# A change to a kernel

A Trainium2 kernel in raw Bass. Each change is traced through the code before it is run; then its result is given, and at the end why.

## The inputs

From the reference program:

~~~python
D_MODEL = 1024
BATCH = 1
SEQ = 256
DEPTH = 2
GRID_W = 64
CTX_LEN = 256
N_MIXERS = 3
NORM_EPS = 1e-6
CHUNK = 64
GLA_HEADS = 4
GLA_KEY = D_MODEL // 2
GLA_VAL = D_MODEL
GLA_DK = GLA_KEY // GLA_HEADS
GLA_DV = GLA_VAL // GLA_HEADS
GLA_RANK = 16
GLA_GATE_NORM = 16.0
GLA_IN = 2 * GLA_KEY + 2 * GLA_VAL + 2 * GLA_RANK
RW_HEAD = 64
RW_HEADS = D_MODEL // RW_HEAD
RW_DECAY_LORA = 64
RW_A_LORA = 64
RW_G_LORA = 160
RW_GN_EPS = 64e-5
MB_INNER = 2 * D_MODEL
MB_HEADDIM = 64
MB_HEADS = MB_INNER // MB_HEADDIM
MB_GROUPS = 4
MB_HPG = MB_HEADS // MB_GROUPS
MB_STATE = 128
MB_BC = MB_GROUPS * MB_STATE
MB_CONV_W = 5
MB_CONV_CH = MB_INNER + 2 * MB_BC
MB_IN = 2 * MB_INNER + 2 * MB_BC + 2 * MB_HEADS
D_FF = 2816
N_EXPERTS = 8
TOP_K = 2
D_FF_EXPERT = 3584
N_GLA = len(range(0, DEPTH, N_MIXERS))
N_RWKV = len(range(1, DEPTH, N_MIXERS))
N_MAMBA = len(range(2, DEPTH, N_MIXERS))
N_DENSE = len(range(0, DEPTH, 2))
N_MOE = len(range(1, DEPTH, 2))
~~~

The reference program's inputs, by name, type and shape:

~~~text
x: float32 [1, 256, 1024]
c: float32 [1, 1024]
ctx: float32 [1, 256, 1024]
c_ctx: float32 [1024]
mod_w: float32 [2, 1024, 6144]
mod_b: float32 [2, 6144]
norm_g: float32 [2, 4, 1024]
gla_w_in: float32 [1, 1024, 3104]
gla_w_g2: float32 [1, 2, 16, 512]
gla_b_g: float32 [1, 2, 512]
gla_norm_g: float32 [1, 256]
gla_w_out: float32 [1, 1024, 1024]
rw_mu: float32 [1, 6, 1024]
rw_w_rkv: float32 [1, 3, 1024, 1024]
rw_w_o: float32 [1, 1024, 1024]
rw_w0: float32 [1, 2, 1024]
rw_w1: float32 [1, 2, 1024, 64]
rw_w2: float32 [1, 2, 64, 1024]
rw_a0: float32 [1, 2, 1024]
rw_a1: float32 [1, 2, 1024, 64]
rw_a2: float32 [1, 2, 64, 1024]
rw_g1: float32 [1, 1024, 160]
rw_g2: float32 [1, 160, 1024]
rw_k_k: float32 [1, 1024]
rw_k_a: float32 [1, 1024]
rw_r_k: float32 [1, 16, 64]
rw_ln_g: float32 [1, 1024]
rw_ln_b: float32 [1, 1024]
mb_w_in: float32 [0, 1024, 5184]
mb_conv_w: float32 [0, 5, 3072]
mb_conv_b: float32 [0, 3072]
mb_dt_bias: float32 [0, 2, 32]
mb_a_log: float32 [0, 2, 32]
mb_d: float32 [0, 32]
mb_norm_g: float32 [0, 2048]
mb_w_out: float32 [0, 2048, 1024]
ff_w_gu: float32 [1, 1024, 5632]
ff_w_d: float32 [1, 2816, 1024]
moe_router: float32 [1, 1024, 8]
moe_w_gu: float32 [1, 8, 1024, 7168]
moe_w_d: float32 [1, 8, 3584, 1024]
~~~

## The kernel

This version passes the check below. Parts that the changes do not touch are left out, as marked.

~~~python
import concourse.bass as bass
from concourse import mybir
from contextlib import ExitStack
import numpy as np
F32 = mybir.dt.float32
ALU = mybir.AluOpType
ACT = mybir.ActivationFunctionType
AX = mybir.AxisListType
P = 128
D = 1024
KT = D // P
SEG = 256
TOK = 2 * SEG
CH = 64
NCH = TOK // CH
EPS = 1e-6
GH, GDK, GDV, GRANK = 4, 128, 256, 16
# ... lines 18 to 20 left out
RING = 6
SLOT = 2048
# ... lines 23 to 25 left out
VEC = {}
# ... lines 27 to 31 left out
HP = D // P
SC = SEG // CH
GW = 64
GRK = 160
# ... lines 36 to 43 stand in the diff
        def sb(name, cols):
            return ctx.enter_context(nc.sbuf_tensor(name, [P, cols], F32))
# ... lines 46 to 52 stand in the diff
        gain = sb("gain", 2 * 4 * 16)
        csil = sb("csil", 16)
        ident = sb("ident", P)
        ones = sb("ones", P)
        chunk_reset = sb("chunk_reset", TOK)
        masks2 = sb("masks2", 2 * P)
        mask_fwd, mask_bwd = masks2[:, 0:P], masks2[:, P:2 * P]
        sq = sb("sq", 2 * TOK)
# ... lines 61 to 68 stand in the diff
            n = 1
            for d in dims:
                n *= d
            assert off + n <= ARENA, (off, n)
            v = arena[:, off:off + n]
            if len(dims) == 2:
                return v.rearrange("p (a b) -> p a b", a=dims[0])
            if len(dims) == 3:
                return v.rearrange("p (a b c) -> p a b c", a=dims[0], b=dims[1])
            return v
# ... lines 79 to 86 left out
        R = at(12288, KT, TOK)
# ... lines 88 to 133 left out
        for d in range(2):
# ... lines 135 to 140 left out
            last = halves(own[12]) if d == 0 else [v[:, :].rearrange("p (a b) -> p a b", a=HP) for v in (std, rstd)]
# ... lines 142 to 144 left out
            WORK[d]["e3"] = X[:, :, CH * (2 + d):CH * (2 + d) + CH]
            WORK[d]["t"], WORK[d]["kka"] = halves(own[7])
            WORK[d]["V"] = WORK[d]["T"]
            WORK[d]["ST"] = X[:, :, CH * d:CH * d + CH]
# ... lines 149 to 176 stand in the diff
            "sq_ready sq_used std_ready nt_ready h_ready post_done "
            "pj pj_out gla_prep_v gla_prep_s kd_t kd_t_out "
            "att att_out att_m sup snew sinter y_out fn_sq fn_ss fn_std fn_done "
# ... lines 180 to 186 stand in the diff
            return mods[:, c:c + 1]
        def pre_gain(layer, sub, k, sg):
            c = (layer * 4 + 2 * sub) * 16 + 2 * k + (1 - sg)
            return gain[:, c:c + 1]
        def post_gain(layer, sub, k, sg):
            c = (layer * 4 + 2 * sub + 1) * 16 + 2 * k + (1 - sg)
# ... lines 193 to 204 stand in the diff
            return bank[:, 0:SEG].rearrange("p (c t) -> p c t", c=SC)
        def tok_cols(sg):
            return slice(SEG * sg, SEG * sg + SEG)
        pe_s = [sem(f"scan_pe{d}") for d in range(2)]
        dv_s = [sem(f"scan_dve{d}") for d in range(2)]
        ac_s = [sem(f"scan_act{d}") for d in range(2)]
# ... lines 211 to 216 stand in the diff
            return [v[:, :, i * 256:i * 256 + width] for i in range(n)]
        chunks, frees, first = [], [], {}
        def stream(name, views, said, start, step):
            first[name] = len(chunks)
# ... lines 221 to 242 left out
        KEY_PJ = [p + 34 for p in PJ1]
        MIX_DONE = [PJ1[sg] + n for sg, ns in enumerate(((1, 18, 42, 50), (1, 18, 42, 50, 58, 60))) for n in ns]
        for sg in range(2):
# ... lines 246 to 252 stand in the diff
            PE_STEPS.append(["NT"] + ["Mrb"] * lat + ["Lak"] + ["Mrk"] * lat + ["Vt", "Bt", "T0", "Kt"]
                            + [x for l in levels for x in [f"X{l}"] + [f"TT{l - 1}"] * (l > 1) + [f"TX{l}"]]
                            + ["W", "TT5", "SA"] + ["y"] * lat + ["U"])
# ... lines 256 to 271 left out
        def slot(cid, k):
            v = ring[:, (cid % RING) * SLOT:(cid % RING + 1) * SLOT]
            return v.rearrange("p (k n) -> p k n", k=k)
        def arrived(eng, cid):
            eng.wait_ge(w_in[cid % RING], 16 * (cid // RING + 1))
        block = ctx.enter_context(nc.Block())
        @block.sync
        def _(sp):
# ... lines 280 to 282 left out
            for n, pack in enumerate(PACKS):
                row = 0
                for name, rows in pack:
# ... lines 286 to 290 left out
                    sp.dma_start(packs[row:row + rows, n, :], v.rearrange("(r c) -> r c", c=P)).then_inc(S["vec_in"], 16)
                    row += rows
            for cid, src in enumerate(chunks):
                if cid >= RING:
                    sp.wait_ge(*frees[cid - RING])
                for lat, name in enumerate(("rw_k1", "rw_o")):
                    if cid == first[name]:
                        for d in range(2):
                            sp.wait_ge(dv_s[d], DVS.before(lat, SC))
                kk, cc = src.shape[1], src.shape[2]
                dst = ring[:, (cid % RING) * SLOT:(cid % RING) * SLOT + kk * cc].rearrange("p (k n) -> p k n", k=kk)
                sp.dma_start(dst, src).then_inc(w_in[cid % RING], 16)
                if cid == RING - 1:
                    sp.wait_ge(S["vec_out"], 3)
                    sp.wait_ge(S["x_t_out"], KT)
                    sp.wait_ge(S["zeroed"], 1)
                    for d in range(2):
# ... lines 308 to 330 stand in the diff
        @block.gpsimd
        def _(pool):
            g = nc.gpsimd
            n = [0]
            def link(ins):
                n[0] += 1
                ins.then_inc(S["p_chain"], 1)
                pool.wait_ge(S["p_chain"], n[0])
            link(g.memset(ident[:, :], 0.0))
            g.affine_select(out=ident[:, :], in_=ident[:, :], compare_op=ALU.not_equal, fill=1.0, base=0,
                            pattern=[[-1, P]], channel_multiplier=1).then_inc(S["consts"], 1)
            g.memset(ones[:, :], 1.0).then_inc(S["consts"], 1)
            link(g.memset(chunk_reset[:, :], 1.0))
            g.memset(chunk_reset[:, ::CH], 0.0).then_inc(S["consts"], 1)
# ... lines 345 to 348 left out
            g.affine_select(out=mask_fwd[:, :], in_=mask_fwd[:, :], compare_op=ALU.is_ge, fill=0.0, base=0,
                            pattern=[[1, P]], channel_multiplier=-1).then_inc(S["consts"], 1)
            g.affine_select(out=mask_bwd[:, :], in_=mask_bwd[:, :], compare_op=ALU.is_ge, fill=0.0, base=0,
                            pattern=[[-1, P]], channel_multiplier=1).then_inc(S["consts"], 1)
            pool.wait_ge(S["consts"], 5)
            link(g.memset(mask_fwd[0:CH, CH:P], 0.0))
            g.memset(mask_bwd[CH:P, 0:CH], 0.0).then_inc(S["consts"], 1)
# ... lines 356 to 359 left out
            for q in range(2):
                rows = slice(CH * q, CH * q + CH)
                def select(v, op, base, mult, pattern):
                    g.affine_select(out=v[rows], in_=v[rows], compare_op=op, fill=0.0, base=base,
                                    pattern=pattern, channel_multiplier=mult).then_inc(S["masks1"], 1)
# ... lines 365 to 387 left out
            for sg in range(2):
# ... lines 389 to 392 left out
                for dst, src in ([(LW1[:, :, CH * d:CH * d + CH], A["rw_w1"][0, d].rearrange("(k p) n -> p k n", p=P)) for d in range(2)]
# ... lines 394 to 397 left out
                    pool.dma_start(dst, src).then_inc(S["rw_small"], 16)
# ... lines 399 to 408 left out
            pool.dma_start(GW2B[0:GRK - P, :], A["rw_g2"][0, P:GRK, :]).then_inc(S["rw_small"], 16)
            pool.wait_ge(S["post_done"], 3 * KT)
            pool.dma_start(RT[:, :, :], A["moe_router"][0].rearrange("(k p) n -> p k n", p=P)).then_inc(S["rt_in"], 16)
# ... lines 412 to 422 stand in the diff
            def norm_stats(n, width):
                for k in range(KT):
# ... lines 425 to 427 left out
            pe.wait_ge(S["consts"], 6)
            pe.wait_ge(S["vec_in"], 16 * sum(len(p) for p in PACKS))
            for n, pack in enumerate(PACKS):
                rows = sum(r for _, r in pack)
                T.transpose(ps[6][:, n * P:n * P + rows], packs[0:rows, n, :], ident[0:rows, 0:rows]).then_inc(S["vec_t"], 1)
# ... lines 433 to 439 left out
            def modulation():
                bank = ps[6]
# ... lines 442 to 608 left out
            def segment(sg):
# ... lines 610 to 626 left out
                if sg:
                    project(first["rw_r1"], mix(sg), SEG, 4)
                    src = mix(sg)
# ... lines 630 to 633 left out
            def scan(lat, i):
                bank = [ps[4 * d:4 * d + 4] for d in range(2)]
# ... lines 636 to 707 left out
            for p in range(HP):
# ... lines 709 to 711 left out
                T.matmul(by_chunk(ps[p % 2]), HEAD_ONES[:, :], U1[:, :, p, :], start=True, stop=True).then_inc(S["b_mm"], 1)
# ... lines 713 to 717 left out
            for p in range(HP):
# ... lines 719 to 723 left out
                if p >= 2:
                    pe.wait_ge(S["o_in"], p - 1)
# ... lines 726 to 728 left out
            pe.wait_ge(S["o_in"], HP)
            for i in range(4):
                arrived(pe, first["rw_o"] + i)
                w = slot(first["rw_o"] + i, KT)
                for j in range(2):
                    b = next_bank()
                    for k in range(KT):
# ... lines 736 to 746 stand in the diff
                        ins = T.transpose(ps[2 * t + q][:, (k % 4) * P:(k % 4) * P + P], H3[:, k, t * P:t * P + P], ident[:, :])
                    ins.then_inc(S["h_tm"], 1)
            pe.wait_ge(S["rt_in"], 16)
# ... lines 750 to 753 left out
            ins.then_inc(S["logits"], 1)
            pe.wait_ge(S["sel"], 1)
            T.matmul(ps[5][:, 0:NE], BEFORE[:, :], SEL[:, 0, :], start=True, stop=True)
            T.matmul(ps[5][:, NE:2 * NE], ones[:, :], SEL[:, 0, :], start=True, stop=False)
            T.matmul(ps[5][:, NE:2 * NE], BEFORE[:, :], SEL[:, 1, :], start=False, stop=True)
            for t in range(2):
                ins = T.matmul(ps[5][:, 2 * NE:3 * NE], ones[:, :], SEL[:, t, :], start=(t == 0), stop=(t == 1))
# ... lines 761 to 829 stand in the diff
                for q in range(2):
                    for k in range(4 * q, 4 * q + 4):
                        ins = T.transpose(ps[2 * t + q][:, (k % 4) * P:(k % 4) * P + P],
                                          X[:, k, SEG + t * P:SEG + t * P + P], ident[:, :])
                    ins.then_inc(S["out_t"], 1)
        @block.scalar
        def _(act):
            C = nc.scalar
            n_link = [0]
            def link(ins):
                n_link[0] += 1
                ins.then_inc(S["s_chain"], 1)
                act.wait_ge(S["s_chain"], n_link[0])
            def norm_stats(n, src, width):
                for k in range(KT):
                    if KT * n + k >= 2:
                        act.wait_ge(S["sq_used"], KT * n + k - 1)
                    C.activation(sq[:, (k % 2) * TOK:(k % 2) * TOK + width], src[:, k, :], ACT.Square).then_inc(S["sq_ready"], 1)
                act.wait_ge(S["sq_used"], KT * n + KT)
                C.activation(std[:, 0:width], ps[7][:, 0:width], ACT.Sqrt, scale=1.0 / D, bias=EPS).then_inc(S["std_ready"], 1)
# ... lines 850 to 857 left out
            for k in range(KT):
                act.wait_ge(S["x_t"], k + 1)
                C.copy(X[:, k, :], ps[k % 6][:, :]).then_inc(S["x_t_out"], 1)
            act.wait_ge(S["vec_out"], 3)
            for n, name in enumerate(("c", "c_ctx")):
                C.activation(csil[:, n::2], vecs[:, VEC[name]:VEC[name] + KT], ACT.Silu).then_inc(S["csil"], 1)
# ... lines 864 to 868 left out
            def empty(dst, func=ACT.Copy, rows=P, width=TOK, **kw):
# ... lines 870 to 872 left out
                src = ps[n % 6][0:rows, 0:width]
                if len(dst.shape) == 3:
                    src = src.rearrange("p (c t) -> p c t", c=SC)
                C.activation(dst, src, func, **kw).then_inc(S["pj_out"], 1)
# ... lines 877 to 881 left out
            def prep(d, between):
# ... lines 883 to 885 left out
                for h in range(GH):
                    col = VEC["gla_b_g"] + GH * d + h
# ... lines 888 to 892 left out
                C.activation(E[:, :, :], E[:, :, :], ACT.Ln, bias=1.0).then_inc(S["gla_prep_s"], 1)
                between(1)
                act.wait_ge(S["gla_prep_v"], 5 * d + 1)
                C.activation(E[:, :, :], LA[:, :, :], ACT.Exp, scale=1.0 / 16).then_inc(S["gla_prep_s"], 1)
                between(2)
                act.wait_ge(S["gla_prep_v"], 5 * d + 2)
                C.activation(E[:, :, :], LA[:, :, :], ACT.Exp, scale=-1.0 / 16).then_inc(S["gla_prep_s"], 1)
                between(3)
                act.wait_ge(S["gla_prep_v"], 5 * d + 4)
                C.activation(E[:, :, :], LA[:, :, :], ACT.Exp, scale=-1.0 / 16).then_inc(S["gla_prep_s"], 1)
# ... lines 903 to 910 left out
            for h in range(GH):
                act.wait_ge(S["sinter"], 2 * (NCH - 1) * (h + 1))
                for vt in range(2):
                    C.copy(Y1[:, 2 * h + vt, :], ps[2 + vt][:, :]).then_inc(S["y_out"], 1)
            act.wait_ge(S["y_out"], 2 * GH)
            for h in range(GH):
                for vt in range(2):
                    if h >= 1:
                        act.wait_ge(S["fn_ss"], 2 * h)
                    C.activation(sq[:, vt * TOK:vt * TOK + TOK], Y1[:, 2 * h + vt, :], ACT.Square).then_inc(S["fn_sq"], 1)
# ... lines 921 to 923 left out
                C.activation(std[:, :], ps[h % 2][:, :], ACT.Sqrt, scale=1.0 / GDV, bias=EPS).then_inc(S["fn_std"], 1)
# ... lines 925 to 931 left out
            for p in range(FT // 2):
                for j in range(2):
# ... lines 934 to 937 left out
                    C.activation(SIL[:, n % 4, :], ps[4 * (p % 2) + j][:, :], ACT.Silu).then_inc(S["ff_sil"], 1)
            act.wait_ge(S["ffd"], FT // 2)
            for k in range(KT):
                C.copy(O2[:, k, :], ps[k][:, :]).then_inc(S["ffd_out"], 1)
# ... lines 942 to 945 left out
            def norm_root(sg, p):
                act.wait_ge(S["kn_max"], HP * sg + p + 1)
                q = slice((p % 2) * TOK, (p % 2) * TOK + SEG)
                C.activation(ntmp[:, q], ntmp[:, q], ACT.Sqrt).then_inc(S["kn_sqrt"], 1)
            def segment(sg):
# ... lines 951 to 953 left out
                for hid, func, base, dst in ((WL, ACT.Tanh, "rw_w0", SG), (AL, ACT.Copy, "rw_a0", AA)):
                    empty(hid[:, :], func, width=SEG)
                    for d in range(2):
                        for p in range(HP):
                            col = VEC[base] + HP * d + p
                            empty(pairs(dst[d], p), ACT.Sigmoid, width=SEG, bias=vecs[:, col:col + 1])
                for p in range(HP):
# ... lines 961 to 964 left out
                    col = VEC["rw_k_k"] + p
                    C.activation(sq[:, (p % 2) * TOK:(p % 2) * TOK + SEG], ps[n % 6][:, 0:SEG], ACT.Square,
                                 scale=vecs[:, col:col + 1]).then_inc(S["k_sq"], 1)
# ... lines 968 to 981 left out
            def before_scan(g):
                for d in range(2):
                    w = WORK[d]
                    act.wait_ge(pre_v[d], 3 * g + 2)
                    C.activation(w["e1"], w["e1"], ACT.Exp, scale=-DECAY).then_inc(pre_s[d], 1)
                    C.activation(w["e3"], w["sum"], ACT.Exp, scale=DECAY).then_inc(pre_s[d], 1)
                    act.wait_ge(pre_s[d], 3 * g + 2)
                    C.activation(w["e2"], w["sum"], ACT.Exp, scale=-DECAY).then_inc(pre_s[d], 1)
            def scan(lat, i):
                def step(d, dst, src, func, scale, need):
                    for c, n in need:
                        act.wait_ge(c.sems[d], c.value(lat, i, n))
                    C.activation(dst, src, func, scale=scale).then_inc(ac_s[d], 1)
# ... lines 995 to 1041 left out
            for p in range(HP):
# ... lines 1043 to 1045 left out
                C.activation(sq[:, (p % 2) * TOK:(p % 2) * TOK + SEG], pairs(YY, p), ACT.Square).then_inc(S["var_sq"], 1)
# ... lines 1047 to 1049 left out
                C.activation(std[:, 0:SEG], ps[4 + p % 2][:, 0:SEG], ACT.Sqrt, scale=1.0 / CH, bias=64e-5).then_inc(S["var_std"], 1)
# ... lines 1051 to 1055 left out
            norm_stats(7, X[:, :, tok_cols(1)], SEG)
            modulate(4, H3, 1, 1, (1,))
            for n in range(4):
                act.wait_ge(S["h_tm"], n + 1)
                C.copy(HTM[:, n // 2, 512 * (n % 2):512 * (n % 2) + 512], ps[n][:, :]).then_inc(S["h_tm_out"], 1)
# ... lines 1061 to 1088 stand in the diff
                C.copy(OT[:, n // 2, 512 * (n % 2):512 * (n % 2) + 512], ps[n][:, :]).then_inc(S["out_c"], 1)
        @block.vector
        def _(dve):
            Vv = nc.vector
            n_link = [0]
            def link(ins):
                n_link[0] += 1
                ins.then_inc(S["v_chain"], 1)
                dve.wait_ge(S["v_chain"], n_link[0])
# ... lines 1098 to 1149 left out
            for d in range(2):
# ... lines 1151 to 1161 left out
                last = CH - 1 if d == 0 else 0
# ... lines 1163 to 1184 left out
            for h in range(GH):
# ... lines 1186 to 1195 left out
                Vv.tensor_tensor(ATT[:, h % 2, :], ATT[:, h % 2, :], ATB[:, :], ALU.add).then_inc(S["att_m"], 1)
# ... lines 1197 to 1269 left out
            def segment(sg):
# ... lines 1271 to 1273 left out
                for j in (1, 4, 2, 3, 0, 5)[:4 + 2 * sg]:
# ... lines 1275 to 1278 left out
                    for k in range(KT):
                        col = VEC["rw_mu"] + KT * j + k
# ... lines 1281 to 1285 left out
            def keys(sg):
                if sg == 0:
                    link(Vv.tensor_scalar(KAM[:, :], vecs[:, VEC["rw_k_a"]:VEC["rw_k_a"] + HP], -1.0, 1.0, ALU.mult, ALU.add))
                for p in range(HP + 1):
# ... lines 1290 to 1295 left out
                    if p >= 1:
# ... lines 1297 to 1303 left out
                        col = VEC["rw_k_k"] + o
# ... lines 1305 to 1325 left out
            def scan(lat, i):
# ... lines 1327 to 1329 left out
                def over(v):
# ... lines 1331 to 1344 left out
                def add(d, dst, a, b, *what):
                    need(d, *what)
                    Vv.tensor_tensor(dst, a, b, ALU.add).then_inc(dv_s[d], 1)
# ... lines 1348 to 1375 left out
                for d in range(2):
                    mult(d, blocks(w[d]["TT"]), blocks(w[d]["NT"]), over2(LM[0][d]), (ACS, "NT"))
                    need(d)
                    Vv.tensor_tensor(w[d]["TT"], over2(ident[:, :], HP), w[d]["TT"], ALU.subtract).then_inc(dv_s[d], 1)
# ... lines 1380 to 1433 left out
            for p in range(HP):
                dve.wait_ge(S["b_mm"], p + 1)
                Vv.tensor_tensor(VT[:, :, p, :], VT[:, :, p, :], bank3(p % 2), ALU.mult).then_inc(S["b_out"], 1)
            for p in range(HP):
                dve.wait_ge(S["mean_mm"], p + 1)
                Vv.scalar_tensor_tensor(YY[:, :, p, :], bank3(2 + p % 2), -1.0 / CH, YY[:, :, p, :],
                                        ALU.mult, ALU.add).then_inc(S["mean_sub"], 1)
            for p in range(HP):
# ... lines 1442 to 1447 left out
                link(Vv.tensor_scalar(y, y, vecs[:, gc:gc + 1], vecs[:, bc:bc + 1], ALU.mult, ALU.add))
                dve.wait_ge(S["b_out"], p + 1)
                link(Vv.tensor_tensor(y, y, VT[:, :, p, :], ALU.add))
                dve.wait_ge(S["gate_mm"], p + 1)
                Vv.tensor_tensor(y, y, bank3(6 + p % 2), ALU.mult).then_inc(S["o_in"], 1)
# ... lines 1453 to 1459 stand in the diff
                other = LOG[:, t, :].unsqueeze(1).to_broadcast([P, NE, NE])
                link(Vv.tensor_tensor(GT[:, t, :, :], other, mine, ALU.is_gt))
                link(Vv.tensor_tensor(EQ[:, t, :, :], other, mine, ALU.is_equal))
                link(Vv.tensor_tensor(EQ[:, t, :, :], EQ[:, t, :, :], TRI[:, :, :], ALU.mult))
                link(Vv.tensor_tensor(GT[:, t, :, :], GT[:, t, :, :], EQ[:, t, :, :], ALU.add))
                link(Vv.reduce_sum(SEL[:, t, :], GT[:, t, :, :], axis=AX.X))
                link(Vv.reduce_max(MX[:, t:t + 1], LOG[:, t, :], axis=AX.X))
            for t in range(2):
                ins = Vv.tensor_scalar(EXL[:, t, :], LOG[:, t, :], MX[:, t:t + 1], None, ALU.subtract)
            ins.then_inc(S["ex_in"], 1)
# ... lines 1470 to 1515 stand in the diff
        "rw_g2", "rw_k_k", "rw_k_a", "rw_r_k", "rw_ln_g", "rw_ln_b", "ff_w_gu", "ff_w_d", "moe_router", "moe_w_gu",
        "moe_w_d"]
# ... lines 1518 to 1529 left out
~~~

## The check

Each version is built for the chip and then run in the instruction-level simulator with its race detector on. The run must end, and the outputs must be finite and agree with the reference within bounds. A version can fail by a data race, a semaphore race, a deadlock, NaN or inf, wrong values, a read of memory that it has not written, or a refusal by the build. The simulator fills memory that was never written with NaN and refuses most reads of bytes that still belong to an earlier tile. The race detector takes semaphore waits and drains, with what follows from them, as order. Queue order serves between TensorE's matmuls and transposes, except in the row-tile case below; on another engine it does not order a compute instruction's write after an earlier compute instruction's read, whatever the distance. It also counts as data races, when nothing orders them, two engines on one PSUM bank and 32-partition quadrant, reads included; two matmuls from different row tiles of one tiling mode into one bank and quadrant; and two Pool instructions in which different Q7 cores both read or both write the same 16 partitions, the cores being counted from each operand's start partition. A wait on an engine's compute instruction covers its earlier compute instructions. Most reads of SBUF or PSUM bytes last written under another tensor's name are refused, padding included.

## Change 1, to the kernel above

~~~diff
--- before.py
+++ after.py
@@ -36,8 +36,15 @@
 DECAY = float(np.exp(-0.5))
 N_MASKS = 2 * (5 + 6 * 2 * 2)
 NE, FE = 8, 3584
-UNITS = FE // 512 * 4 + FE // SEG
-assert UNITS % RING == 0
+CAP = 112
+PARTS = -(-SEG // CAP)
+MORE_ITEMS = (PARTS - 1) * NE
+GCOLS = 896
+GT_N = GCOLS // P
+GROUPS = FE // GCOLS
+GU_UNITS, GU_RING, GU_SLOT = 2 * GROUPS * 4, 8, 2 * GCOLS
+WD_UNITS, WD_RING, WD_SLOT = FE // SEG, 7, 2 * D
+assert GU_UNITS % GU_RING == 0 and WD_UNITS % WD_RING == 0
 def hybrid_backbone(nc, A, out):
     ctx = ExitStack()
     with ctx:
@@ -46,7 +53,9 @@
         def sem(name):
             return ctx.enter_context(nc.semaphore(name))
         X = sb("x_stream", KT * TOK)[:, :].rearrange("p (k t) -> p k t", k=KT)
-        ring = sb("weight_ring", RING * SLOT)
+        ARENA = 32000
+        ring_arena = sb("ring_arena", RING * SLOT + ARENA)
+        ring, arena = ring_arena[:, 0:RING * SLOT], ring_arena[:, RING * SLOT:]
         vecs = sb("vecs", 3 * P)
         mods = sb("mods", 2 * 96)
         totals = sb("totals", NCH)
@@ -61,8 +70,6 @@
         std = sb("std", TOK)
         rstd = sb("rstd", TOK)
         ntmp = sb("ntmp", 2 * TOK)
-        ARENA = 32000
-        arena = sb("arena", ARENA)
         banks = ctx.enter_context(nc.psum_tensor("banks", [P, 8 * 512], F32))
         ps = [banks[:, 512 * i:512 * i + 512] for i in range(8)]
         def at(off, *dims):
@@ -149,28 +156,30 @@
         U1 = at(4096, SC, HP, CH)
         GW2A, GW2B = at(18432, D), at(19456, D)
         O3 = at(20480, KT, SEG)
-        H3 = at(0, KT, SEG)
-        HTM = at(2048, 2, D)
-        XG = at(4096, KT, P)
-        HX = at(5120, FE // P, P)
-        SX = at(8704, 2, 512)
-        HH = at(9728, 2, 512)
-        YS = at(10752, D)
-        PG = at(11776, 2, P)
-        PW = at(12032, 2, P)
-        PWT = at(12288, SEG)
-        YA = at(12544, KT, SEG)
-        RT = at(14592, KT, NE)
-        LOG = at(14656, 2, NE)
-        SEL, CMB, RK0, RK1, EXL = (at(14672 + 16 * n, 2, NE) for n in range(5))
-        GT, EQ = at(14752, 2, NE, NE), at(14880, 2, NE, NE)
-        TRI = at(15008, NE, NE)
-        SLOTS = at(15072, P)
-        BEFORE = at(15200, P)
-        MX = at(15328, 2)
-        MORE = at(15330, 3 * NE)
-        OT = at(15360, 2, D)
-        more_i = at(17408, 2 * NE + 1).bitcast(mybir.dt.int32)
+        H3 = at(2048, KT, SEG)
+        HTM = at(4096, 2, D)
+        XG = at(6144, KT, CAP)
+        HX = at(7040, FE // P, CAP)
+        SX = at(10176, GT_N, CAP)
+        YS = at(10960, D)
+        PG = at(11984, 2, CAP)
+        PW = at(12208, 2, CAP)
+        PWT = at(12432, SEG)
+        YA = at(12688, KT, SEG)
+        RT = at(14736, KT, NE)
+        LOG, SEL, EXL, RK0 = (at(14800 + 16 * n, 2, NE) for n in range(4))
+        CMB, RK = (at(14864 + 16 * PARTS * n, 2, PARTS * NE) for n in range(2))
+        GT, EQ = at(14960, 2, NE, NE), at(15088, 2, NE, NE)
+        TRI = at(15216, NE, NE)
+        SLOTS = at(15280, P)
+        BEFORE = at(15408, P)
+        MX = at(15536, 2)
+        OT = at(15600, 2, D)
+        OVER, BELOW, COUNT = (masks2[:, 16 * n:16 * n + MORE_ITEMS] for n in range(3))
+        EXPERT = masks2[:, 48:48 + MORE_ITEMS].bitcast(mybir.dt.int32)
+        more_i = masks2[:, 64:64 + 2 * MORE_ITEMS + 1].bitcast(mybir.dt.int32)
+        gu_slots = [ring_arena[:, GU_SLOT * i:GU_SLOT * i + GU_SLOT] for i in range(GU_RING)]
+        wd_slots = [arena[:, 17664 + WD_SLOT * i:17664 + WD_SLOT * i + WD_SLOT] for i in range(WD_RING)]
         S = {n: sem(n) for n in (
             "x_in vec_in small_in consts zeroed "
             "ff_mm x_t x_t_out vec_t vec_out csil mod_mm mod_acc mod_part mod_out "
@@ -180,7 +189,7 @@
             "ff_sil ff_hid ffd ffd_out "
             "rw_small mix_ready k_sq kn_mm kn_max kn_sqrt kn_rcp kn_done masks1 "
             "st_zero off_zero u_ready b_mm b_out mean_mm mean_sub var_sq var_mm var_std yn gate_mm o_in "
-            "h_tm h_tm_out rt_in logits ex_in ex_out sel pos route pg xg xg_out sil hh tr tr_out yd_out sc sc_out moe_w "
+            "h_tm h_tm_out rt_in logits ex_in ex_out sel pos route pg xg xg_out sil hh pwt pwt_out yd_out sc sc_out gu_used wd_used "
             "v_chain s_chain p_chain out_t out_c stored").split()}
         def mod(layer, j, k, sg):
             c = 96 * layer + 2 * (8 * j + k) + (1 - sg)
@@ -193,12 +202,12 @@
             return gain[:, c:c + 1]
         def second_items(eng, item):
             eng.wait_ge(S["route"], 1)
-            with eng.Fori(0, NE) as e:
-                over = eng.value_load(more_i[0:1, bass.ds(e, 1)], min_val=0, max_val=1)
-                n = eng.value_load(more_i[0:1, bass.ds(e + NE, 1)], min_val=NE, max_val=2 * NE)
+            with eng.Fori(0, MORE_ITEMS) as x:
+                over = eng.value_load(more_i[0:1, bass.ds(x, 1)], min_val=0, max_val=1)
+                n = eng.value_load(more_i[0:1, bass.ds(x + MORE_ITEMS, 1)], min_val=NE, max_val=NE + MORE_ITEMS)
                 with eng.If(over > 0):
-                    item(e, n)
-            return eng.value_load(more_i[0:1, 2 * NE:2 * NE + 1], min_val=NE, max_val=2 * NE)
+                    item(x, n)
+            return eng.value_load(more_i[0:1, 2 * MORE_ITEMS:2 * MORE_ITEMS + 1], min_val=NE, max_val=NE + MORE_ITEMS)
         def two_banks(b):
             return banks[:, 512 * b:512 * b + 1024].rearrange("p (a b) -> p a b", a=HP)
         def by_chunk(bank):
@@ -211,6 +220,8 @@
         pre_v = [sem(f"pre_dve{d}") for d in range(2)]
         pre_s = [sem(f"pre_act{d}") for d in range(2)]
         w_in = [sem(f"w_in{i}") for i in range(RING)]
+        gu_in = [sem(f"gu_in{i}") for i in range(GU_RING)]
+        wd_in = [sem(f"wd_in{i}") for i in range(WD_RING)]
         N_SMALL = 2
         def cols256(w, n, width=256):
             v = w.rearrange("(k p) n -> p k n", p=P)
@@ -246,7 +257,6 @@
             for n, name in ((1, "k"), (2, "v"), (0, "r"))[:2 + sg]:
                 stream(f"rw_{name}{sg}", cols256(rkv[n], 4), "pj", PJ1[sg] + 34 + 8 * "kvr".index(name), 2)
         stream("rw_o", cols256(A["rw_w_o"][0], 4), "pj", PROJ_END[1], 2)
-        cid_moe = len(chunks)
         levels = range(1, 6)
         PE_STEPS, DV_STEPS, AC_STEPS = [], [], []
         for lat in range(2):
@@ -308,23 +318,24 @@
                         sp.dma_start(W2[16 * d:16 * d + 16, d, :], A["gla_w_g2"][0, d]).then_inc(S["small_in"], 16)
             gu, wd = A["moe_w_gu"][0], A["moe_w_d"][0]
             def expert(e, n):
-                u = 0
-                for j in range(FE // 512):
+                for g in range(GROUPS):
                     for half in range(2):
-                        for kh in range(2):
-                            col = half * FE + 512 * j
-                            src = gu[e, :, col:col + 512].rearrange("(k p) n -> p k n", p=P)[:, 4 * kh:4 * kh + 4, :]
-                            sp.wait_ge(S["moe_w"], UNITS * n + u + 1)
-                            sp.dma_start(slot(cid_moe + u, 4), src).then_inc(w_in[(cid_moe + u) % RING], 16)
-                            u += 1
-                for i in range(FE // SEG):
-                    src = wd[e, SEG * i:SEG * i + SEG, :].rearrange("(k p) n -> p k n", p=P)
-                    sp.wait_ge(S["moe_w"], UNITS * n + u + 1)
-                    sp.dma_start(slot(cid_moe + u, 2), src).then_inc(w_in[(cid_moe + u) % RING], 16)
-                    u += 1
+                        col = half * FE + GCOLS * g
+                        for kp in range(4):
+                            u = 8 * g + 4 * half + kp
+                            src = gu[e, 256 * kp:256 * kp + 256, col:col + GCOLS].rearrange("(k p) n -> p k n", p=P)
+                            sp.wait_ge(S["gu_used"], GU_UNITS * n + u + 1)
+                            sp.dma_start(gu_slots[u % GU_RING].rearrange("p (k n) -> p k n", k=2), src).then_inc(gu_in[u % GU_RING], 16)
+                for u in range(WD_UNITS):
+                    src = wd[e, SEG * u:SEG * u + SEG, :].rearrange("(k p) n -> p k n", p=P)
+                    sp.wait_ge(S["wd_used"], WD_UNITS * n + u + 1)
+                    sp.dma_start(wd_slots[u % WD_RING].rearrange("p (k n) -> p k n", k=2), src).then_inc(wd_in[u % WD_RING], 16)
             with sp.Fori(0, NE) as e:
                 expert(e, e)
-            second_items(sp, expert)
+            def more(x, n):
+                e = sp.value_load(EXPERT[0:1, bass.ds(x, 1)], min_val=0, max_val=NE - 1)
+                expert(e, n)
+            second_items(sp, more)
             sp.wait_ge(S["out_c"], 4)
             sp.dma_start(out[0].rearrange("(t p) d -> p t d", p=P), OT[:, :, :]).then_inc(S["stored"], 16)
             sp.wait_ge(S["stored"], 16)
@@ -412,11 +423,16 @@
             link(g.memset(TRI[:, :, :], 1.0))
             link(g.memset(BEFORE[:, :], 1.0))
             link(g.memset(YA[:, :, :], 0.0))
+            link(g.memset(YS[0:CAP, :], 0.0))
+            link(g.memset(PWT[0:CAP, :], 0.0))
             g.affine_select(out=TRI[:, :, :], in_=TRI[:, :, :], compare_op=ALU.is_gt, fill=0.0, base=0,
                             pattern=[[1, NE], [-1, NE]], channel_multiplier=0).then_inc(S["consts"], 1)
             g.affine_select(out=BEFORE[:, :], in_=BEFORE[:, :], compare_op=ALU.is_gt, fill=0.0, base=0,
                             pattern=[[1, P]], channel_multiplier=-1).then_inc(S["consts"], 1)
             g.iota(SLOTS[:, :], pattern=[[1, P]], base=0, channel_multiplier=0, allow_small_or_imprecise_dtypes=True).then_inc(S["consts"], 1)
+            pool.wait_ge(S["o_in"], HP)
+            pool.wait_ge(S["b_mm"], HP)
+            g.iota(EXPERT, pattern=[[0, PARTS - 1], [1, NE]], base=0, channel_multiplier=0).then_inc(S["consts"], 1)
         @block.tensor
         def _(pe):
             T = nc.tensor
@@ -736,11 +752,13 @@
                         ins = T.matmul(by_chunk(b), w[:, k, j * P:j * P + P], YY[:, :, k, :],
                                        start=(k == 0), stop=(k == KT - 1))
                     ins.then_inc(S["pj"], 1)
+            T.transpose(ps[7][:, 0:P], ident[:, :], ident[:, :]).then_inc(S["gu_used"], GU_RING)
             pe.wait_ge(S["pj_out"], tile[0])
             norm_stats(6, SEG)
             norm_stats(7, SEG)
+            T.transpose(ps[5][:, 0:P], ident[:, :], ident[:, :]).then_inc(S["wd_used"], WD_RING)
             pe.wait_ge(S["h_ready"], 5 * KT)
-            pe.wait_ge(S["consts"], 9)
+            pe.wait_ge(S["consts"], 10)
             for t in range(2):
                 for q in range(2):
                     for k in range(4 * q, 4 * q + 4):
@@ -761,69 +779,65 @@
             ins.then_inc(S["pos"], 1)
             pe.wait_ge(S["h_tm_out"], 4)
             pe.wait_ge(S["route"], 1)
-            T.transpose(ps[7][:, 0:P], ident[:, :], ident[:, :]).then_inc(S["moe_w"], RING)
-            def unit(n, u, k):
-                v = cid_moe + u
-                pe.wait_ge(w_in[v % RING], 16 * (v // RING + 1) + 16 * (UNITS // RING) * n)
-                return slot(v, k)
+            def scatter(n, q):
+                if q < 2:
+                    pe.wait_ge(S["yd_out"], 2 * n)
+                    pe.wait_ge(S["pwt_out"], n)
+                else:
+                    pe.wait_ge(S["sc_out"], 4 * n + q - 1)
+                for k in (2 * q, 2 * q + 1):
+                    ins = T.matmul(ps[4 + q % 2][:, (k % 2) * SEG:(k % 2) * SEG + SEG], YS[0:CAP, k * P:k * P + P],
+                                   PWT[0:CAP, :], start=True, stop=True)
+                ins.then_inc(S["sc"], 1)
             def item(n):
                 pe.wait_ge(S["pg"], 4 * n + 4)
-                for q in range(2):
-                    pe.wait_ge(S["tr_out"], 7 * n)
-                    for k in range(4 * q, 4 * q + 4):
+                pe.wait_ge(S["pwt_out"], n)
+                pe.wait_ge(S["sc_out"], 4 * n)
+                for q in range(4):
+                    for k in (2 * q, 2 * q + 1):
                         for t in range(2):
-                            ins = T.matmul(ps[4 + q][:, (k % 4) * P:(k % 4) * P + P], HTM[:, t, k * P:k * P + P],
+                            ins = T.matmul(ps[4 + q // 2][:, (k % 4) * CAP:(k % 4) * CAP + CAP], HTM[:, t, k * P:k * P + P],
                                            PG[:, t, :], start=(t == 0), stop=(t == 1))
                     ins.then_inc(S["xg"], 1)
-                pe.wait_ge(S["yd_out"], 2 * n)
+                for g in range(GROUPS):
+                    for half in range(2):
+                        pe.wait_ge(S["sil" if half == 0 else "hh"], 2 * GROUPS * n + 2 * g)
+                        for kp in range(4):
+                            u = 8 * g + 4 * half + kp
+                            pe.wait_ge(gu_in[u % GU_RING], 16 * (u // GU_RING + 1) + 16 * (GU_UNITS // GU_RING) * n)
+                            if g == 0 and half == 0:
+                                pe.wait_ge(S["xg_out"], 4 * n + kp + 1)
+                            w = gu_slots[u % GU_RING].rearrange("p (k n) -> p k n", k=2)
+                            for c, kk in [(c, kk) for c in range(GT_N) for kk in range(2)]:
+                                bank = ps[2 * half + c // 4]
+                                for h in range(2):
+                                    ins = T.matmul(bank[CH * h:CH * h + CH, (c % 4) * CAP:(c % 4) * CAP + CAP],
+                                                   w[:, kk, c * P + CH * h:c * P + CH * h + CH], XG[:, 2 * kp + kk, :],
+                                                   start=(kp == 0 and kk == 0 and c % 4 == 0), stop=(kp == 3 and kk == 1),
+                                                   skip_group_check=True)
+                            ins.then_inc(S["gu_used"], 1)
+                    if g == 0:
+                        pe.wait_ge(S["xg_out"], 4 * n + 4)
+                    scatter(n, g)
+                pe.wait_ge(S["sc_out"], 4 * n + 3)
                 for t in range(2):
-                    ins = T.transpose(ps[6][:, t * P:t * P + P], PW[:, t, :], ident[:, :])
-                ins.then_inc(S["xg"], 1)
-                pe.wait_ge(S["xg_out"], 3 * n + 3)
-                pe.wait_ge(S["sc_out"], 4 * n)
-                u = 0
-                def turn(j):
-                    pe.wait_ge(S["hh"], 7 * n + j + 1)
-                    if j >= 2:
-                        pe.wait_ge(S["tr_out"], 7 * n + j - 1)
-                    for q in range(4):
-                        ins = T.transpose(ps[4 + j % 2][:, q * P:q * P + P], HH[:, j % 2, q * P:q * P + P], ident[:, :])
-                    ins.then_inc(S["tr"], 1)
-                for j in range(7):
-                    if j >= 2:
-                        pe.wait_ge(S["hh"], 7 * n + j - 1)
-                    for half in range(2):
-                        for kh in range(2):
-                            w = unit(n, u, 4)
-                            for k in range(4):
-                                kk = 4 * kh + k
-                                ins = T.matmul(ps[2 * (j % 2) + half][:, :], XG[:, kk, :], w[:, k, :],
-                                               start=(kk == 0), stop=(kk == KT - 1))
-                            ins.then_inc(S["moe_w"], 1)
-                            u += 1
-                    if j >= 1:
-                        turn(j - 1)
-                turn(6)
-                for i in range(FE // SEG):
-                    w = unit(n, u, 2)
-                    if i % 2 == 0:
-                        pe.wait_ge(S["tr_out"], 7 * n + i // 2 + 1)
+                    ins = T.transpose(ps[4][0:CAP, t * P:t * P + P], PW[:, t, :], ident[:, :])
+                ins.then_inc(S["pwt"], 1)
+                for u in range(WD_UNITS):
+                    pe.wait_ge(wd_in[u % WD_RING], 16 * (u // WD_RING + 1) + 16 * (WD_UNITS // WD_RING) * n)
+                    pe.wait_ge(S["hh"], 2 * GROUPS * n + 2 * ((2 * u + 1) // GT_N) + 2)
+                    w = wd_slots[u % WD_RING].rearrange("p (k n) -> p k n", k=2)
                     for k in range(2):
                         for h in range(2):
-                            ins = T.matmul(ps[6 + h][:, :], HX[:, 2 * i + k, :], w[:, k, 512 * h:512 * h + 512],
-                                           start=(i == 0 and k == 0), stop=(i == FE // SEG - 1 and k == 1))
-                    ins.then_inc(S["moe_w"], 1)
-                    u += 1
-                pe.wait_ge(S["yd_out"], 2 * n + 2)
-                for k in range(KT):
-                    ins = T.matmul(ps[k // 2][:, (k % 2) * SEG:(k % 2) * SEG + SEG], YS[:, k * P:k * P + P], PWT[:, :],
-                                   start=True, stop=True)
-                    if k % 2:
-                        ins.then_inc(S["sc"], 1)
+                            ins = T.matmul(ps[6 + h][0:CAP, :], HX[:, 2 * u + k, :], w[:, k, 512 * h:512 * h + 512],
+                                           start=(u == 0 and k == 0), stop=(u == WD_UNITS - 1 and k == 1))
+                    ins.then_inc(S["wd_used"], 1)
             with pe.Fori(0, NE) as e:
                 item(e)
-            items = second_items(pe, lambda e, n: item(n))
-            pe.wait_ge(S["sc_out"], 4 * items)
+            items = second_items(pe, lambda x, n: item(n))
+            for q in range(4):
+                scatter(items, q)
+            pe.wait_ge(S["sc_out"], 4 * items + 4)
             norm_stats(8, SEG)
             pe.wait_ge(S["post_done"], 4 * KT)
             for t in range(2):
@@ -1061,28 +1075,24 @@
             act.wait_ge(S["ex_in"], 1)
             C.activation(EXL[:, :, :], EXL[:, :, :], ACT.Exp).then_inc(S["ex_out"], 1)
             def item(n):
-                for q in range(2):
-                    act.wait_ge(S["xg"], 3 * n + q + 1)
-                    C.copy(XG[:, 4 * q:4 * q + 4, :], ps[4 + q][:, :].rearrange("p (a b) -> p a b", a=4)).then_inc(S["xg_out"], 1)
-                act.wait_ge(S["xg"], 3 * n + 3)
-                C.copy(PWT[:, :], ps[6][:, 0:SEG]).then_inc(S["xg_out"], 1)
-                for j in range(8):
-                    if j < 7:
-                        act.wait_ge(S["moe_w"], RING + UNITS * n + 4 * j + 2)
-                        if j >= 2:
-                            act.wait_ge(S["hh"], 7 * n + j - 1)
-                        C.activation(SX[:, j % 2, :], ps[2 * (j % 2)][:, :], ACT.Silu).then_inc(S["sil"], 1)
-                    if j >= 1:
-                        act.wait_ge(S["tr"], 7 * n + j)
-                        C.copy(HX[:, 4 * (j - 1):4 * j, :], ps[4 + (j - 1) % 2][:, :].rearrange("p (a b) -> p a b", a=4))\
-                            .then_inc(S["tr_out"], 1)
-                act.wait_ge(S["moe_w"], RING + UNITS * (n + 1))
+                for q in range(4):
+                    act.wait_ge(S["xg"], 4 * n + q + 1)
+                    C.copy(XG[:, 2 * q:2 * q + 2, :], ps[4 + q // 2][:, (q % 2) * 2 * CAP:(q % 2) * 2 * CAP + 2 * CAP]
+                           .rearrange("p (a b) -> p a b", a=2)).then_inc(S["xg_out"], 1)
+                for g in range(GROUPS):
+                    act.wait_ge(S["gu_used"], GU_RING + GU_UNITS * n + 8 * g + 4)
+                    act.wait_ge(S["hh"], 2 * GROUPS * n + 2 * g)
+                    C.activation(SX[:, 0:4, :], ps[0][:, 0:4 * CAP].rearrange("p (a b) -> p a b", a=4), ACT.Silu).then_inc(S["sil"], 1)
+                    C.activation(SX[:, 4:7, :], ps[1][:, 0:3 * CAP].rearrange("p (a b) -> p a b", a=3), ACT.Silu).then_inc(S["sil"], 1)
+                act.wait_ge(S["pwt"], n + 1)
+                C.copy(PWT[0:CAP, :], ps[4][0:CAP, 0:SEG]).then_inc(S["pwt_out"], 1)
+                act.wait_ge(S["wd_used"], WD_RING + WD_UNITS * (n + 1))
                 for h in range(2):
-                    C.copy(YS[:, 512 * h:512 * h + 512], ps[6 + h][:, :]).then_inc(S["yd_out"], 1)
+                    C.copy(YS[0:CAP, 512 * h:512 * h + 512], ps[6 + h][0:CAP, :]).then_inc(S["yd_out"], 1)
             with act.Fori(0, NE) as e:
                 item(e)
-            items = second_items(act, lambda e, n: item(n))
-            act.wait_ge(S["sc_out"], 4 * items)
+            items = second_items(act, lambda x, n: item(n))
+            act.wait_ge(S["sc_out"], 4 * items + 4)
             norm_stats(8, YA, SEG)
             for n in range(4):
                 act.wait_ge(S["out_t"], n + 1)
@@ -1453,7 +1463,7 @@
             post(6, O3, SEG, 1, 0, (1,))
             normalise(7, 4, X[:, :, tok_cols(1)], SEG)
             dve.wait_ge(S["logits"], 1)
-            dve.wait_ge(S["consts"], 9)
+            dve.wait_ge(S["consts"], 10)
             link(Vv.tensor_copy(LOG[:, :, :], ps[4][:, 0:2 * NE].rearrange("p (a b) -> p a b", a=2)))
             for t in range(2):
                 mine = LOG[:, t, :].unsqueeze(2).to_broadcast([P, NE, NE])
@@ -1470,46 +1480,51 @@
             Vv.tensor_scalar(SEL[:, :, :], SEL[:, :, :], 1.5, None, ALU.is_lt).then_inc(S["sel"], 1)
             dve.wait_ge(S["sel"], 1)
             dve.wait_ge(S["ex_out"], 1)
-            link(Vv.tensor_tensor(CMB[:, :, :], SEL[:, :, :], EXL[:, :, :], ALU.mult))
-            link(Vv.reduce_sum(MX[:, :], CMB[:, :, :], axis=AX.X))
+            link(Vv.tensor_tensor(EXL[:, :, :], SEL[:, :, :], EXL[:, :, :], ALU.mult))
+            link(Vv.reduce_sum(MX[:, :], EXL[:, :, :], axis=AX.X))
             link(Vv.reciprocal(MX[:, :], MX[:, :]))
-            link(Vv.tensor_tensor(CMB[:, :, :], CMB[:, :, :], MX[:, :].unsqueeze(2).to_broadcast([P, 2, NE]), ALU.mult))
+            for q in range(PARTS):
+                link(Vv.tensor_tensor(CMB[:, :, NE * q:NE * q + NE], EXL[:, :, :], MX[:, :].unsqueeze(2).to_broadcast([P, 2, NE]), ALU.mult))
             dve.wait_ge(S["pos"], 1)
             link(Vv.scalar_tensor_tensor(RK0[:, :, :], ps[5][:, 0:2 * NE].rearrange("p (a b) -> p a b", a=2), 1.0,
                                          SEL[:, :, :], ALU.add, ALU.mult))
-            link(Vv.tensor_scalar(RK0[:, :, :], RK0[:, :, :], -1.0, None, ALU.add))
-            link(Vv.tensor_scalar(RK1[:, :, :], RK0[:, :, :], -float(P), None, ALU.add))
-            over, last, tmp = MORE[:, 0:NE], MORE[:, NE:2 * NE], MORE[:, 2 * NE:3 * NE]
-            link(Vv.memset(tmp, 1.0))
-            link(Vv.tensor_scalar(over, ps[5][:, 2 * NE:3 * NE], P + 0.5, None, ALU.is_gt))
-            link(Vv.tensor_tensor_scan(last, tmp, over, float(NE), ALU.mult, ALU.add))
-            link(Vv.tensor_copy(more_i[:, 2 * NE:2 * NE + 1], last[:, NE - 1:NE]))
-            link(Vv.tensor_tensor(tmp, last, over, ALU.subtract))
-            link(Vv.tensor_copy(more_i[:, 0:NE], over))
-            Vv.tensor_copy(more_i[:, NE:2 * NE], tmp).then_inc(S["route"], 1)
+            for q in range(PARTS):
+                link(Vv.tensor_scalar(RK[:, :, NE * q:NE * q + NE], RK0[:, :, :], -1.0 - float(CAP * q), None, ALU.add))
+            for q in range(PARTS - 1):
+                link(Vv.tensor_scalar(OVER[:, NE * q:NE * q + NE], ps[5][:, 2 * NE:3 * NE], CAP * (q + 1) + 0.5, None, ALU.is_gt))
+            link(Vv.memset(BELOW, 1.0))
+            link(Vv.tensor_tensor_scan(COUNT, BELOW, OVER, float(NE), ALU.mult, ALU.add))
+            link(Vv.tensor_copy(more_i[:, 2 * MORE_ITEMS:2 * MORE_ITEMS + 1], COUNT[:, MORE_ITEMS - 1:MORE_ITEMS]))
+            link(Vv.tensor_tensor(BELOW, COUNT, OVER, ALU.subtract))
+            link(Vv.tensor_copy(more_i[:, 0:MORE_ITEMS], OVER))
+            Vv.tensor_copy(more_i[:, MORE_ITEMS:2 * MORE_ITEMS], BELOW).then_inc(S["route"], 1)
             dve.wait_ge(S["route"], 1)
-            def item(part, e, n):
-                rk = (RK0, RK1)[part]
-                dve.wait_ge(S["sc_out"], 4 * n)
-                dve.wait_ge(S["xg"], 3 * n)
+            def add_out(n, q):
+                dve.wait_ge(S["sc"], 4 * n + q + 1)
+                v = YA[:, 2 * q:2 * q + 2, :]
+                Vv.tensor_tensor(v, v, ps[4 + q % 2][:, :].rearrange("p (a b) -> p a b", a=2), ALU.add).then_inc(S["sc_out"], 1)
+            def item(x, n):
+                dve.wait_ge(S["xg"], 4 * n)
+                dve.wait_ge(S["pwt"], n)
                 for t in range(2):
-                    pos = rk[:, t, :][:, bass.ds(e, 1)]
-                    wt = CMB[:, t, :][:, bass.ds(e, 1)]
-                    Vv.tensor_scalar(PG[:, t, :], SLOTS[:, :], pos, None, ALU.is_equal).then_inc(S["pg"], 1)
-                    Vv.tensor_scalar(PW[:, t, :], SLOTS[:, :], pos, wt, ALU.is_equal, ALU.mult).then_inc(S["pg"], 1)
-                for j in range(7):
-                    dve.wait_ge(S["sil"], 7 * n + j + 1)
-                    dve.wait_ge(S["moe_w"], RING + UNITS * n + 4 * j + 4)
-                    if j >= 2:
-                        dve.wait_ge(S["tr"], 7 * n + j - 1)
-                    Vv.tensor_tensor(HH[:, j % 2, :], SX[:, j % 2, :], ps[2 * (j % 2) + 1][:, :], ALU.mult).then_inc(S["hh"], 1)
-                for q in range(4):
-                    dve.wait_ge(S["sc"], 4 * n + q + 1)
-                    v = YA[:, 2 * q:2 * q + 2, :]
-                    Vv.tensor_tensor(v, v, ps[q][:, :].rearrange("p (a b) -> p a b", a=2), ALU.add).then_inc(S["sc_out"], 1)
+                    pos = RK[:, t, :][:, bass.ds(x, 1)]
+                    wt = CMB[:, t, :][:, bass.ds(x, 1)]
+                    Vv.tensor_scalar(PG[:, t, :], SLOTS[:, 0:CAP], pos, None, ALU.is_equal).then_inc(S["pg"], 1)
+                    Vv.tensor_scalar(PW[:, t, :], SLOTS[:, 0:CAP], pos, wt, ALU.is_equal, ALU.mult).then_inc(S["pg"], 1)
+                for g in range(GROUPS):
+                    dve.wait_ge(S["sil"], 2 * GROUPS * n + 2 * g + 2)
+                    dve.wait_ge(S["gu_used"], GU_RING + GU_UNITS * n + 8 * g + 8)
+                    t0 = GT_N * g
+                    Vv.tensor_tensor(HX[:, t0:t0 + 4, :], SX[:, 0:4, :], ps[2][:, 0:4 * CAP].rearrange("p (a b) -> p a b", a=4),
+                                     ALU.mult).then_inc(S["hh"], 1)
+                    Vv.tensor_tensor(HX[:, t0 + 4:t0 + 7, :], SX[:, 4:7, :], ps[3][:, 0:3 * CAP].rearrange("p (a b) -> p a b", a=3),
+                                     ALU.mult).then_inc(S["hh"], 1)
+                    add_out(n, g)
             with dve.Fori(0, NE) as e:
-                item(0, e, e)
-            second_items(dve, lambda e, n: item(1, e, n))
+                item(e, e)
+            items = second_items(dve, item)
+            for q in range(4):
+                add_out(items, q)
             post(8, YA, SEG, 1, 1, (1,))
 _INS = ["x", "c", "ctx", "c_ctx", "mod_w", "mod_b", "norm_g", "gla_w_in", "gla_w_g2", "gla_b_g", "gla_norm_g",
         "gla_w_out", "rw_mu", "rw_w_rkv", "rw_w_o", "rw_w0", "rw_w1", "rw_w2", "rw_a0", "rw_a1", "rw_a2", "rw_g1",
~~~

### Trace

1. The hunks, in order.
 - Constants: CAP=112, PARTS=3, MORE_ITEMS=16, GCOLS=896, GT_N=7, GROUPS=4. GU has 32 units in 8 slots of 1792; WD has 14 units in 7 slots of 2048.
 - `ring` and `arena` become views of one tensor `ring_arena`.
 - The MoE layout is repacked. `OVER, BELOW, COUNT, EXPERT, more_i` move into `masks2`; `gu_slots` and `wd_slots` are new.
 - Semaphores: `moe_w tr tr_out` go; `gu_used wd_used pwt pwt_out gu_in wd_in` come.
 - `second_items` loops over 16 items. SP streams the new units and loads the expert number from `EXPERT`.
 - Pool zeroes `YS` and `PWT` and writes `EXPERT` by iota; `consts` ends at 10.
 - PE: two release transposes (banks 7 and 5), a delayed `scatter` in banks 4/5, gather in banks 4/5 in four parts, gate/up in banks 0-3, down in banks 6/7.
 - ACT: four `XG` copies, two Silu copies per group, then `PWT` and `YS`.
 - DVE: `RK`/`CMB` of three parts, overflow flags, products straight into `HX`, `add_out` per group.

2. Layout. HX 7040+28*112=10176, SX +784=10960, YS +1024=11984, PG 12208, PW 12432, PWT 12688, YA 14736, RT 14800, four 16-wide tiles to 14864, CMB and RK (48 each) to 14960, GT 15088, EQ 15216, TRI 15280, SLOTS 15408, BEFORE 15536, MX 15538, OT 15600..17648. `wd_slots` run 17664..32000, exactly ARENA. `gu_slots` end at 14336 of the joint tensor, which is arena column 2048, where H3 now starts. In `masks2` the last view ends at 64+33=97 of 256. Nothing overlaps among the new views.

3. Do the first weight loads overwrite live data? `gu_used` rises by 8 on a transpose issued after the rw_o matmuls; the Trainium skill's TensorE page says MATMULs complete in program order, so the ring reads are over. `wd_used` rises after `norm_stats(7, SEG)`, whose squares read X after the RWKV `post`; O3 at 20480..22528 should then be consumed. The lines just before ACT's `norm_stats(7, ...)` call are left out, so the exact post gate is not in print. The bank 7 transpose follows the `o_in` HP wait, which covers DVE's last gate read. The bank 5 one follows the `pj_out` wait.

4. Unit counts. SP waits `GU_UNITS * n + u + 1`. At n=0 u=7 needs 8, the initial value; u=8 needs 9, so PE has released unit 0, the same slot; u=31 needs 32, so unit 23 is released. At n=1 u=0 needs 33, which is unit 24, slot 0 again. PE waits `gu_in` for 16*(u//8+1)+64n, which matches four fills per item. WD: u=7 needs 8, so unit 0 is released; the fill value 16*(u//7+1)+32n matches. Each slot has its own semaphore and one DMA in flight. No cycle appears: WD releases depend on `hh` of the same item, and its GU units are already sent.

5. Pool and `EXPERT`. Pool passed `post_done` 3*KT before these memsets, in its printed order. `EXPERT` increments `consts` to 10, DVE waits 10 before it reaches `route`, and SP waits `route` before loading it. The pattern counts 2*8=16 elements for a 16-column output; how the builder treats a two-dimension pattern on a flat view is not in the code. The initial scatter of item 0 reads `YS[0:CAP]` and `PWT[0:CAP]`, both zeroed and covered by PE's wait on 10.

6. Gather, item n=0. PE:
 `for q in range(4): for k in (2 * q, 2 * q + 1): for t in range(2): ins = T.matmul(ps[4 + q // 2][:, (k % 4) * CAP:...` then `ins.then_inc(S["xg"], 1)`.
 q=0: k=0,1, bank 4, columns 0..224, `xg`=1. q=1: k=2,3, bank 4 again, columns 224..448, `xg`=2. q=2 and q=3: bank 5 twice.
 ACT: `act.wait_ge(S["xg"], 4 * n + q + 1)` then `C.copy(XG[:, 2 * q:2 * q + 2, :], ps[4 + q // 2]...`. For q=0 it needs only `xg`>=1 and then reads bank 4, columns 0..224, all 128 partitions.
 Question: what keeps PE's q=1 matmuls off bank 4 during that read? The waits `pg`, `pwt_out` and `sc_out` all stand before the q loop, and within the loop there is none. PE first waits on `xg_out` in the gate/up loop, `if g == 0 and half == 0: pe.wait_ge(S["xg_out"], 4 * n + kp + 1)`, after all four parts are written.
 ACT's wait of 1 does not cover q=1 either, because that increment makes the value 2. So an ACT read of bank 4 and PE writes to bank 4, in the same four quadrants, are unordered. The columns are disjoint, but the Trainium skill's PSUM page says disjoint columns of one bank and quadrant still collide, and the check counts by bank and quadrant. The same pair exists in bank 5 for q=2 against q=3.
 The old code put each of its two parts in its own bank, so this exposure is new.

7. Could another edge order it? DVE waits `xg` at 4n only for the next item, and `pg` comes earlier. SP touches neither bank. ACT's earlier instructions do not delay PE inside the loop. No edge exists, so the race is found on item 0 whichever routing the data gives.

8. Gate/up accumulation. `start` is set only for kp=0, kk=0, c%4==0, per half h. For bank 0, c=0 clears the bits in its two quadrants; c=1..3 find clear bits and overwrite, then add. Bank 1 starts at c=4. Halves h=0,1 are column tiles of the same row tile. Group g+1 waits `sil` 8n+2g for banks 0/1 and `hh` for banks 2/3, counting the previous group's two increments. This closes.

9. Scatter and the remaining hazards. Scatter q=0 at g=0 comes after `xg_out` 4n+4, so banks 4/5 are evacuated. q=2 waits `sc_out` 4n+1, q=3 waits 4n+2, and the `PW` transposes in bank 4 wait 4n+3, which covers DVE's q=2 read. DVE reaches `add_out(n, 0)` after the g=0 products, so PE's wait at g=2 is reachable. ACT rewrites SX after `hh` 8n+2g. `YS` and `PWT` are rewritten after `wd_used` and `pwt` increments that follow the scatter matmuls in PE order. `PG` and `PW` wait `xg` 4n and `pwt` n. The final scatter after the loops brings `sc_out` to 4*items+4, as PE and ACT wait.

10. Operands and arithmetic. Transposes of `PW` give 112 output partitions; down matmuls give [0:112, 512], one bank each. `RK` for part q is position minus 112q; flags compare against 112(q+1)+0.5; n runs from 8. The values come out consistent.

11. Weighing. The only fault the printed lines show is the gather of step 6: TensorE writes part q=1 into bank 4 while ScalarE may be copying part q=0 from it, with no wait between. It holds for every schedule the detector considers and is met in the first expert. The iota form is the remaining doubt, on the build side. The forecast is a PSUM bank data race.

Verdict before the run: it fails with a data race (chance of passing: 4 in 100).

### Result

The version failed with a data race.

~~~text
PsumBankConflict: PSUM bank conflict (core 0): Activation READ(banks) and the earlier PE WRITE(banks) both use PSUM bank 4, partitions 0-31, and nothing orders them: the earlier instruction is PE instruction #6154 and engine Activation is only synchronized with PE instructions through #6150.
Prior Instruction I-8681 :  PE Matmult out=[dt.float32@banks_set+2384:[[4096, 128], [1, 112]]] in=[dt.float32@ring_arena_set+24384:[[44288, 128], [1, 112]], dt.float32@ring_arena_set+17792:[[44288, 128], [1, 128]]] start_tensor_calc=False stop_tensor_calc=True tile_size=(128, 128) tile_position=(0, 0)  update:S[xg]++1
Current Instruction I-12600 : ACT TensorCopy wait:S[xg]>=R[Activation_tmp_12597] out=[dt.float32@ring_arena_set+18432:[[44288, 128], [1, 224]]] in=[dt.float32@banks_set+2048:[[4096, 128], [1, 224]]]  update:S[xg_out]++1
~~~

## Trying a fix

Step 6 found this fault: PE #6154, Matmult I-8681 at banks+2384, is the q=1 part in bank 4; I-12600 reads 224 columns at banks+2048. Each copy must wait for its bank's second part. Separately, step 10 missed that `item(x, n)` selects column x where overflow flags need `NE + x`.

~~~diff
--- before.py
+++ after.py
@@ -1077,5 +1077,5 @@
             def item(n):
                 for q in range(4):
-                    act.wait_ge(S["xg"], 4 * n + q + 1)
+                    act.wait_ge(S["xg"], 4 * n + 2 * (q // 2) + 2)
                     C.copy(XG[:, 2 * q:2 * q + 2, :], ps[4 + q // 2][:, (q % 2) * 2 * CAP:(q % 2) * 2 * CAP + 2 * CAP]
                            .rearrange("p (a b) -> p a b", a=2)).then_inc(S["xg_out"], 1)
@@ -1523,5 +1523,5 @@
             with dve.Fori(0, NE) as e:
                 item(e, e)
-            items = second_items(dve, item)
+            items = second_items(dve, lambda x, n: item(x + NE, n))
             for q in range(4):
                 add_out(items, q)
~~~

ACT now waits for 4n+2 before either copy of bank 4 and 4n+4 before either of bank 5. PE adds those increments without waiting on `xg_out`, so no cycle arises, and later increments follow in PE order. The overflow index runs 8 to 23 inside 24 columns, the same form of sum that `more_i` already uses. The remaining risk is a hidden race in the scatter or the weight slots, whose printed waits close. Chance of passing: 83 in 100.

The patched version failed with a data race.

~~~text
PsumBankConflict: PSUM bank conflict (core 0): PE WRITE(banks) and the earlier DVE READ(banks) both use PSUM bank 5, partitions 0-31, and nothing orders them: the earlier instruction is DVE instruction #1256 and engine PE is only synchronized with DVE instructions through #1255. Two engines may not access one 2048-byte PSUM bank within the same 32-partition quadrant at the same time, reads included and whether or not their bytes overlap (here partitions 0-127 on DVE and 0-127 on PE): the bank is one single-ported RAM per partition and the hardware does not arbitrate. On trn2 the NEFF runs to completion and NRT reports TRAINIUM_NC_ERROR_TYPE_PSUM_COLLISION (NRT_EXEC_COMPLETED_WITH_ERR, code 1004), a colliding read can return corrupted data and a colliding Activation or DVE write is mostly dropped; measured for every pairing of a PE write, an Activation read or write and a DVE read or write in one block, clean across quadrants and across banks. Order the two with a semaphore wait, or put them on different banks. (neuron-cc's scheduler fences such pairs, in a pass concourse does not run
~~~

### A second try, on top of the first

The gather fault is gone, and a later one that it hid now shows, on bank 5 between a DVE read and a PE write. DVE's last reader of bank 5 inside the items is `add_out(n, 3)`; just before it stand two `HX` products. PE's last DVE edge in item n is the down loop's `hh` wait of 8n+8, the second product, which fits #1255, with #1256 the add behind it. PE's own `sc_out` wait stops at 4n+3. Between items the gather's wait of 4n covers that add, but after the loops `scatter(items, q)` runs with no gather. For q=1 it waits only `yd_out` and `pwt_out`, then writes bank 5. A repair has to supply `sc_out` of 4*items once, before that final loop, where the edge is missing.

~~~diff
--- before.py
+++ after.py
@@ -836,4 +836,5 @@
                 item(e)
             items = second_items(pe, lambda x, n: item(n))
+            pe.wait_ge(S["sc_out"], 4 * items)
             for q in range(4):
                 scatter(items, q)
~~~

The wait covers the last `add_out` of the last item, so both banks 4 and 5 are read out before the final scatters write. That add needs only `sc` increments which PE has already issued, so no cycle can form, and the total of 4*items+4 is unchanged. The closing norm and transposes use banks evacuated earlier, as `yd_out` and `hh` show. What remains is the numeric comparison, including the overflow parts. Chance of passing: 88 in 100.

The patched version passed the check.

The last run confirms that the three hunks together pass; the patched version was not run on a chip. Both waits cure the races. The first gives up ACT's early copies, the overlap at fault. The last also holds back `scatter(items, 0)`, which did not need it: PE's wait of 4n+3 had already covered DVE's last read of bank 4, and only `scatter(items, 1)` lacked an edge. The final wait could also stand in `scatter`. No run tested the `x + NE` hunk alone, nor shows that an overflow item ran. The first try's "whose printed waits close" is false: the final `scatter(items, 1)` lacked one.

## Why change 1 failed

The deciding rule comes from the check and from the Trainium skill's PSUM page: two engines must not be on one bank and quadrant together, and a colliding read mostly returns wrong data. So a handoff needs an edge for every write to that bank and quadrant, not only for the columns that are read. The earlier kernel had that edge because each gather part filled its own bank.

The second fault falls under the same rule in the other direction: a write must be ordered after another engine's last read of that bank and quadrant. A `hh` count reached before that read cannot supply it. Before the change each item scattered its own result into banks 0 to 3, behind its own `sc_out` wait of 4n, so no scatter was left over after the loops.

On trn2 the collision is reported when the accesses overlap in time, and the read can return wrong data (not run here).

The trace in hindsight. Step 6 decided it, with the right pair of instructions.
Step 8 is false: "Group g+1 waits `sil` 8n+2g"; the code gives group g+1 the value 8n+2g+2.
Step 10 is false: "The values come out consistent". `second_items(dve, item)` passes x from 0, while overflow part q of expert e stands in column 8q+e, so an overflow item would read the columns of one part too early.
Step 11 is false: "The only fault the printed lines show is the gather". The final scatter and the overflow index were in print too. Step 9 passed over the final scatter by checking only its `sc_out` total. The first run stopped before it; the second run met it.
Step 3 rested partly on left-out lines. The patched version, with `EXPERT` unchanged, settles step 5's iota doubt for the build.

To carry over. When a PSUM handoff is split into finer signalled parts, check that no later part writes the bank and quadrant that the consumer may already be reading. For work delayed past a loop, check that its final copy keeps the waits that the next iteration's head supplied.
